# A change to a kernel

A Trainium2 kernel in raw Bass. Each change is traced through the code before it is run; then its result is given, and at the end why.

## The inputs

From the reference program:

~~~python
D_MODEL = 1024
BATCH = 1
SEQ = 512
DEPTH = 1
DEC_BATCH = 8
DEC_SEQ = 8
PAST_LEN = 1024
PAGE_SIZE = 128
MIX_WIDTH = D_MODEL
ATTN_WIDTH = MIX_WIDTH // 2
LRU_WIDTH = MIX_WIDTH - ATTN_WIDTH
N_HEADS = 4
V_DIM = ATTN_WIDTH // N_HEADS
QK_DIM = V_DIM // 2
N_LRU_BLOCKS = 8
LRU_BLOCK = LRU_WIDTH // N_LRU_BLOCKS
CONV_W = 4
LRU_C = 8.0
IN_WIDTH = 3 * ATTN_WIDTH + 2 * LRU_WIDTH
N_GROUPS = 4
EXPERTS_PER_GROUP = 8
N_EXPERTS = N_GROUPS * EXPERTS_PER_GROUP
TOP_K = 2
D_EXPERT = D_MODEL // 4
Q_BLOCK = 128
LN_EPS = 1e-5
DEEPNORM_ALPHA = (2 * DEPTH) ** 0.25
DEEPNORM_BETA = (8 * DEPTH) ** -0.25
kernel_name = 'hymba_diffattn_rglru_hmoe_step'
F32 = jnp.float32
~~~

The reference program's inputs, by name, type and shape:

~~~text
x_prompt: float32 [1, 512, 1024]
x_sample: float32 [8, 8, 1024]
cache_k: float32 [1, 80, 128, 4, 128]
cache_v: float32 [1, 80, 128, 4, 128]
state_h: float32 [1, 8, 512]
state_conv: float32 [1, 8, 3, 512]
page_table: int32 [8, 8]
w_in: float32 [1, 1024, 2560]
lambda_q1: float32 [1, 64]
lambda_k1: float32 [1, 64]
lambda_q2: float32 [1, 64]
lambda_k2: float32 [1, 64]
subln_g: float32 [1, 128]
conv_w: float32 [1, 4, 512]
conv_b: float32 [1, 512]
w_rg_a: float32 [1, 8, 64, 64]
b_rg_a: float32 [1, 8, 64]
w_rg_x: float32 [1, 8, 64, 64]
b_rg_x: float32 [1, 8, 64]
lru_lambda: float32 [1, 512]
w_out: float32 [1, 1024, 1024]
ln1_g: float32 [1, 1024]
ln1_b: float32 [1, 1024]
w_group_router: float32 [1, 1024, 4]
b_group_router: float32 [1, 4]
w_expert_router: float32 [1, 1024, 32]
b_expert_router: float32 [1, 32]
w_gate_e: float32 [1, 32, 1024, 256]
w_up_e: float32 [1, 32, 1024, 256]
w_down_e: float32 [1, 32, 256, 1024]
ln2_g: float32 [1, 1024]
ln2_b: float32 [1, 1024]
~~~

## The kernel

This version passes the check below. Parts that the changes do not touch are left out, as marked.

~~~python
from contextlib import ExitStack
import concourse.bass as bass
from concourse import mybir
F32, I32 = mybir.dt.float32, mybir.dt.int32
BF16, F16 = mybir.dt.bfloat16, mybir.dt.float16
ALU, ACT, AX = mybir.AluOpType, mybir.ActivationFunctionType, mybir.AxisListType
P = 128
D, SEQ, NB, SD, PAST, PAGE = 1024, 512, 8, 8, 1024, 128
NPG = PAST // PAGE
TS = NB * SD
T = SEQ + TS
NT = (T + P - 1) // P
KD = D // P
NH, W = 4, 512
IN_W = 5 * W
NBLK, BLK = 8, 64
HALF = T // 2
XSEG = SEQ + 3
SSEG = SD + 3
XLW = XSEG + NB * SSEG
NG, EPG, NE, FE = 4, 8, 32, 256
CAP = 64
RING = 3
FIRST_X = 3
PAIR0 = NE // 2
PAIRS = PAIR0 + 9
NPAIR = PAIRS + 1
ROUND0, ROUNDS = PAIR0 // RING, PAIRS // RING
TAB0 = 2 * RING * (ROUND0 - 1)
NEXTRA = 2 * PAIRS - NE
I_PAIRS, I_TAB = 0, 1
I_FULL = I_TAB + 2 * PAIRS - TAB0
I_REST, I_PREV = I_FULL + 1, I_FULL + RING
MOREQ = 8
SPARE = 2048
ALPHA, EPS, LRU_C = 2.0 ** 0.25, 1e-5, 8.0
LAM_INIT = 0.8 - 0.6
NEG = -1e30
GUW, DW = 2 * KD * FE, 2 * D
TILEW = GUW + DW
A_XT = 0
A_V = 0
A_XL = 4608
A_LRU = A_XL + 4 * XLW + 4
A_TMP = A_XL
A_KT, A_PE, A_PT, A_V1 = A_XL, A_XL + 4 * 1152, A_XL + 6 * 1152, A_XL + 7 * 1152
A_VN = 18560
A_BD = A_VN + NT * W
A_STG = A_BD + 2 * 4 * P
A_MSK = A_STG + 4 * W
A_WIN = 2 * 2 * TILEW
A_CAT = A_WIN + 2 * KD * W
A_KN = A_CAT + KD * T
A_QD = A_KN + NH * T
A_MOE = RING * 2 * TILEW
A_X1T = A_MOE
A_QZ = A_QD + NB * NH * 32
A_RT = A_X1T + KD * T
A_X = A_QZ + NH * 2 * SEQ
A_MORE = A_X - 4 * D
A_LN = A_X + NT * D
A_SM = A_LN + 2 * D
A_END = 53180
DVE_SUMS = 2
def build(nc, A, O):
    es = ExitStack()
    with es:
        def sem(name):
            return es.enter_context(nc.semaphore(name))
        arena = es.enter_context(nc.sbuf_tensor("arena", [P, A_END], F32))
        ps = es.enter_context(nc.psum_tensor("ps", [P, 8, 512], F32))
        x1_dram = nc.dram_tensor("x1_rows", (2 * T, D), F32, kind="Internal").ap()
        y_rows = nc.dram_tensor("y_rows", (2 * T, D), F32, kind="Internal").ap()
        def area(at, *dims):
            n = 1
            for d in dims:
                n *= d
            v = arena[:, at:at + n]
            if len(dims) == 2:
                v = v.rearrange("p (a b) -> p a b", b=dims[1])
            if len(dims) == 3:
                v = v.rearrange("p (a b c) -> p a b c", b=dims[1], c=dims[2])
            return v
        top = [A_SM]
        def small(*dims):
            n = 1
            for d in dims:
                n *= d
            at = top[0]
            top[0] += n
            assert top[0] <= A_END, top[0]
            return area(at, *dims)
        rtop = [A_RT]
        def rtemp(*dims):
            n = 1
            for d in dims:
                n *= d
            at = rtop[0]
            rtop[0] += n
            assert rtop[0] <= A_X, rtop[0]
            return area(at, *dims)
        xT = area(A_XT, KD, T)
        win = [area(A_WIN + i * KD * W, KD, W) for i in range(2)]
# ... lines 104 to 112 left out
        A_SPARE = A_X
        assert A_SPARE + TILEW <= A_LN + D
        lng, lnb = area(A_LN, D), area(A_LN + D, D)
        kstage = area(A_STG, 2, W)
        rows_in = area(A_STG + 2 * W, W)
# ... lines 118 to 130 left out
        def pages(*parts):
            return [area(at + g * W, W) for at, n in parts for g in range(n)]
        kpages = [pages((A_WIN + NPG * W, 8)), pages((A_QZ + NH * SEQ, 4), (A_V1 + NPG * W, 3), (A_BD + W, 1)), pages((A_WIN, 8))]
        vpages = [pages((A_V1, 8)), pages((A_V, 8)), pages((A_KN, 4), (A_VN, 4))]
# ... lines 135 to 138 left out
        pT = area(A_PT, 9, P)
        osm = [area(A_STG + i * P, P) for i in range(2)]
        oTs = area(A_STG + 2 * P, NB, 32)
        oTq = area(A_STG + 2 * W, NB, 32)
        oTr = area(A_STG + 3 * W, NB, 32)
        wout = area(A_WIN, KD, D)
        x1T = area(A_X1T, KD, T)
        xg = [area(A_MOE, D), area(A_MORE, D), area(A_MORE + D, D)]
        xTm = area(A_MOE + D, KD, P)
        sg = [area(A_MOE + 2 * D + i * P, P) for i in range(2)]
        hid = [area(A_MOE + 2 * D + (2 + i) * P, P) for i in range(2)]
        hT = [area(A_MOE + 2 * D + (4 + i) * P, P) for i in range(2)]
        ysb = [area(at, D) for at in (A_MOE + 2 * D + 6 * P, A_MORE + 2 * D, A_MORE + 3 * D)]
        assert A_MOE + 2 * D + 6 * P + 2 * W <= A_MORE
        yg = area(0, NT, 2, D)
        diag = area(A_MOE, 2 * NT, P)
        out2 = area(2 * NT * D, NT, D)
        sqr = area(3 * NT * D, 2, D)
        assert (3 * NT + 2) * D <= A_MOE
        ident = small(P)
        qcur = small(NH, 32)
        prm = small(4, 40)
        ends = small(4, 36)
        cl = small(4, 4)
        g08 = small(1)
        lex = small(4, 1)
        parti, partf = small(1).bitcast(I32), small(1)
        sc = small(32)
        mx, sm, rc = small(2, 2, NH), small(2, 2, NH), small(2, 2, NH)
        st = small(12)
        mv = small(NT, 2)
# ... lines 170 to 174 left out
        icur, jcur = small(RING).bitcast(I32), small(RING).bitcast(I32)
        wgt = small(2, NT)
        nhalf = small(NT)
        pw = small(NT)
        ssum, nmean, ssq, rstd2 = [small(NT) for _ in range(4)]
        eps2 = small(1)
        wr, rbias = rtemp(KD, NG + NE), rtemp(NG + NE)
        run, more, before, upto = rtemp(NE), rtemp(NE), rtemp(NE), rtemp(NE)
# ... lines 183 to 190 left out
        L = rtemp(NT, NG + NE)
# ... lines 192 to 202 left out
        at = A_X1T + 2 * NT * P
        assert A_MOE + D <= at
        pairoh = area(at, 2 * NT, NPAIR)
        cmp8 = area(at + 2 * NT * NPAIR, 2 * NT, NPAIR)
# ... lines 207 to 209 left out
        at = A_RT - NEXTRA * (NE + 1)
        assert at >= A_MOE + 2 * D + 6 * P + 2 * W
        xsel, xexp = area(at, NEXTRA, NE), area(at + NEXTRA * NE, NEXTRA)
        assert RING == 3 and I_PREV < 48 and 2 * T // (CAP + 1) <= NEXTRA
# ... lines 214 to 241 left out
        s_lgt = sem("logits_psum")
        s_ln2 = sem("ln2_params_in")
        s_re = sem("route_exp_in"); s_rx = sem("route_exp"); s_oh = sem("choice_onehots"); s_rk = sem("ranks_psum")
        s_ab = sem("slot_onehots"); s_tab = sem("slot_table_psum"); s_idx = sem("slot_table_ready"); s_xinfo = sem("further_experts"); s_info = sem("routing_done")
        s_wgu = [[sem(f"w_gate_up{i}_{u}") for u in range(2)] for i in range(RING)]
        s_wd = [[sem(f"w_down{i}_{u}") for u in range(2)] for i in range(RING)]
        s_wsp = sem("spare_slot_weights");
        s_gi = sem("gather_index"); s_gx = [sem(f"rows_gathered{i}") for i in range(RING)]; s_xt = sem("rows_transposed")
        s_xa = sem("xTm_half0"); s_xd = sem("xTm_half1")
        s_gu = [sem(f"gate_up{i}") for i in range(2)]; s_sg = [sem(f"silu{i}") for i in range(2)]
        s_h = [sem(f"hidden{i}") for i in range(2)]; s_ht = [sem(f"hidden_T{i}") for i in range(2)]
        s_hc = [sem(f"hT_ready{i}") for i in range(2)]; s_y = sem("down")
        s_yc = sem("y_copied"); s_yd = [sem(f"y_stored{i}") for i in range(RING)]
        s_yi = sem("store_index")
        s_diag = sem("weights_on_diagonals"); s_yw = sem("rows_weighed")
        s_yg = [sem(f"y_gathered{i}") for i in range(NT)]
        s_mv2 = sem("ln2_mean"); s_sq2 = sem("ln2_squares")
        s_turn = sem("pool_turns"); s_sturn = sem("sync_turns")
        s_fin = sem("result_ready"); s_res = sem("result_stored")
        def rows(t):
            return P if t < NT - 1 else TS
        XL, GL, Q, K_, V_ = 3, 4, 0, 1, 2
        ORDER = [XL, Q, K_, V_, GL]
        w_in = A["w_in"][0]
        STEPS = []
        for i in range(NT - 1):
            n = min(NH, W // ((i + 1) * P))
            STEPS += [(i, range(h, h + n)) for h in range(0, NH, n)]
        ends_tile = [max(n for n, (j, _) in enumerate(STEPS) if j == i) for i in range(NT - 1)]
        def tile_ended(n, after):
            return ends_tile.index(n - after) if n - after in ends_tile else None
        def moe_pairs(engine):
            return engine.value_load(info[0:1, I_PAIRS:I_PAIRS + 1], min_val=PAIR0, max_val=PAIRS)
        def full_rounds(engine, further=0):
            return engine.value_load(info[0:1, I_FULL:I_FULL + 1], min_val=ROUND0, max_val=(PAIRS - further) // RING)
        def moe_size(engine):
            return full_rounds(engine), [engine.value_load(info[0:1, I_REST + n:I_REST + n + 1], min_val=0, max_val=1) for n in range(RING - 1)]
        block = es.enter_context(nc.Block())
        @block.sync
        def _(sp):
            def load_x(t):
                if t < NT - 1:
                    sp.dma_start(x[:, t, :], A["x_prompt"][0, t * P:(t + 1) * P, :]).then_inc(s_x[t], 16)
                else:
                    sp.dma_start(x[0:TS, t, :], A["x_sample"].rearrange("b s d -> (b s) d")).then_inc(s_x[t], 16)
            def load_w(n, cols, done):
                src = w_in[:, ORDER[n] * W:(ORDER[n] + 1) * W].rearrange("(k p) n -> p k n", p=P)
                sp.dma_start(win[n % 2][:, :, cols], src[:, :, cols]).then_inc(done, 16)
# ... lines 290 to 303 left out
            def keys(b):
                at = [sp.value_load(ptab[0:1, bass.ds(b * NPG + g, 1)], min_val=0, max_val=n_phys - 1) for g in range(NPG)]
                if b == 0:
                    sp.wait_ge(s_pj, 25)
                elif b == 1:
                    sp.wait_ge(s_ends, 1)
                elif b == 2:
                    sp.wait_ge(s_pj, 33)
                else:
                    sp.wait_ge(s_ktp[1], 4 * (b - 2))
                for g in range(NPG):
                    sp.dma_start(kpages[b % 3][g], ck[bass.ds(at[g] * PAGE, PAGE), :]).then_inc(s_kin[b % 3], 16)
# ... lines 316 to 330 left out
            def load_gate_up(e, at, done):
                sp.dma_start(arena[:, at:at + GUW // 2], wg[bass.ds(e * D, D), :].rearrange("(p k) f -> p (k f)", p=P)).then_inc(done, 16)
                sp.dma_start(arena[:, at + GUW // 2:at + GUW], wu[bass.ds(e * D, D), :].rearrange("(p k) f -> p (k f)", p=P)).then_inc(done, 16)
            def load_down(e, at, done):
                sp.dma_start(area(at, 2, D), wd[bass.ds(e * FE, FE), :].rearrange("(a p) d -> p a d", p=P)).then_inc(done, 16)
# ... lines 336 to 350 left out
            def next_pair(prev, slot, expert, parts=(0, 1)):
                experts = [expert(u) for u in range(2)]
                for u in parts:
                    sp.wait_ge(s_gu[u], RING * prev + slot + 1)
                    sp.sem_inc(s_sturn, 1)
                    load_gate_up(experts[u], (2 * slot + u) * TILEW, s_wgu[slot][u])
                for u in parts:
                    sp.wait_ge(s_y, RING * prev + slot + 1)
                    sp.sem_inc(s_sturn, 1)
                    load_down(experts[u], (2 * slot + u) * TILEW + GUW, s_wd[slot][u])
# ... lines 361 to 371 left out
            def from_table(prev, slot):
                next_pair(prev, slot, lambda u: sp.value_load(
                    info[0:1, bass.ds(2 * RING * (prev - (ROUND0 - 2)) + 2 * slot + u + I_TAB, 1)], min_val=0, max_val=NE - 1))
# ... lines 375 to 380 left out
            for slot in range(RING - 1):
                with sp.If(rest[slot] > 0):
                    from_table(sp.value_load(info[0:1, I_PREV:I_PREV + 1], min_val=ROUND0 - 1, max_val=(PAIRS - slot - 1) // RING - 1), slot)
            sp.dma_start(x[:, 0:NT - 1, :], x1_dram[0:SEQ].rearrange("(t p) d -> p t d", p=P)).then_inc(s_ln2, 16)
            sp.dma_start(x[0:TS, NT - 1, :], x1_dram[SEQ:T]).then_inc(s_ln2, 16)
            sp.dma_start(lng, A["ln2_g"][0:1, :].to_broadcast([P, D])).then_inc(s_ln2, 16)
            sp.dma_start(lnb, A["ln2_b"][0:1, :].to_broadcast([P, D])).then_inc(s_ln2, 16)
            for slot in range(RING):
                sp.wait_ge(s_yd[slot], 16 * full + 16 * rest[slot] if slot < RING - 1 else 16 * full)
            sp.sem_inc(s_sturn, 1)
            for t in range(NT):
                r = rows(t)
                sp.dma_start(yg[0:r, t], y_rows.rearrange("(k n) d -> n k d", k=2)[t * P:t * P + r]).then_inc(s_yg[t], 16)
            for t in range(NT):
                sp.wait_ge(s_fin, t + 1)
                if t < NT - 1:
                    sp.dma_start(O["y_prompt"][0, t * P:(t + 1) * P, :], out2[:, t, :]).then_inc(s_res, 16)
                else:
                    sp.dma_start(O["y_sample"].rearrange("b s d -> (b s) d"), out2[0:TS, t, :]).then_inc(s_res, 16)
            sp.wait_ge(s_res, 16 * NT)
        @block.gpsimd
        def _(q):
            def pool_link(ins, state=[0]):
                state[0] += 1
                ins.then_inc(s_pch, 1)
                q.wait_ge(s_pch, state[0])
# ... lines 407 to 440 left out
            def values(b, ready):
                at = [q.value_load(ptab[0:1, bass.ds(b * NPG + g, 1)], min_val=0, max_val=n_phys - 1) for g in range(NPG)]
                ready()
                for g_ in range(NPG):
                    q.dma_start(vpages[b % 3][g_], cv[bass.ds(at[g_] * PAGE, PAGE), :]).then_inc(s_vin[b % 3], 16)
            for t in range(NT):
# ... lines 447 to 449 left out
                else:
                    dst = O["k_sample"][0].rearrange("b s h d -> (b s) (h d)")
                q.dma_start(dst, kstage[0:rows(t), t % 2, :]).then_inc(s_kout[t % 2], 16)
            q.wait_ge(s_pev[0], 26)
            q.wait_ge(s_pev[1], 24)
# ... lines 455 to 458 left out
            def row_scale(i):
                q.wait_ge(s_var, i + 1)
                g.tensor_tensor(ss, ss, nhalf[:, 0:NH], ALU.pow).then_inc(s_rs, 1)
# ... lines 462 to 470 left out
            def query(b):
                q.wait_ge(s_sc, b)
                q.wait_ge(s_cst, 3)
                g.tensor_copy(qcur, qd[:, b, :, :] if isinstance(b, int) else
                              arena[:, bass.ds(A_QD + b * (NH * 32), NH * 32)].rearrange("p (h c) -> p h c", h=NH)).then_inc(s_qc, 1)
# ... lines 476 to 483 left out
            def tails_free():
                q.wait_ge(s_pvp, len(STEPS))
                q.wait_ge(s_dc, 2)
                q.wait_ge(s_out, 16 * 6)
# ... lines 488 to 499 left out
            def gather(slot, j):
                if isinstance(j, int):
                    q.sem_inc(s_gi, 1)
                    rows_at = idx[:, j:j + 1]
                else:
                    g.tensor_copy(icur[:, slot:slot + 1], idx[:, bass.ds(j, 1)]).then_inc(s_gi, 1)
                    q.wait_ge(s_gi, j + 1)
                    rows_at = icur[:, slot:slot + 1]
                q.sem_inc(s_turn, 1)
                q.indirect_dma_start(out=xg[slot], out_offset=None, in_=x1_dram, in_offset=bass.IndirectOffsetOnAxis(ap=rows_at, axis=0),
                                     bounds_check=2 * T - 1, oob_is_err=False).then_inc(s_gx[slot], 16)
            def next_gather(prev, slot):
                q.wait_ge(s_xt, 2 * (RING * prev + slot) + 2)
                q.wait_ge(s_gx[slot], 16 * prev + 16)
                q.wait_ge(s_info, 1)
                gather(slot, RING * prev + RING + slot)
            def store(r, slot):
# ... lines 517 to 528 left out
                q.indirect_dma_start(out=y_rows, out_offset=bass.IndirectOffsetOnAxis(ap=rows_at, axis=0), in_=ysb[slot], in_offset=None,
                                     bounds_check=2 * T - 1, oob_is_err=False).then_inc(s_yd[slot], 16)
            gather(0, 0)
            q.wait_ge(s_info, 1)
# ... lines 533 to 536 left out
            def last_full(further):
                return q.value_load(info[0:1, I_PREV:I_PREV + 1], min_val=ROUND0 - 1, max_val=(PAIRS - further) // RING - 1)
# ... lines 539 to 554 left out
        def o_transpose(pe, i):
            pe.wait_ge(s_on, i + 1)
            if i:
                pe.wait_ge(s_oe, i)
            for h in range(NH):
                last = nc.tensor.transpose(ps[:, 7, h * P:(h + 1) * P], osb[i % 2][:, h, :], ident)
            last.then_inc(s_ot, 1)
        @block.tensor
        def _(pe):
            mm, tr = nc.tensor.matmul, nc.tensor.transpose
            pe.wait_ge(s_cst, 1)
            def x_transpose(t):
                pe.wait_ge(s_x[t], 16)
                for half in range(2):
                    if t:
                        pe.wait_ge(s_xe[half], t)
                    for kk in range(4):
                        k = 4 * half + kk
                        last = tr(ps[:, 4 + half, kk * P:kk * P + rows(t)], x[0:rows(t), t, k * P:(k + 1) * P], ident[0:rows(t), 0:rows(t)])
                    last.then_inc(s_xtp, 1)
# ... lines 575 to 577 left out
            def bank_free():
                n = unit[0]
                unit[0] += 1
                if n >= 2:
                    pe.wait_ge(s_pev[n % 2], 2 * (n // 2))
                return 2 * (n % 2)
            def k_rows(t):
                if t >= 2:
                    pe.wait_ge(s_kc, t - 1)
                for h in range(NH):
                    last = tr(ps[0:rows(t), 4 + t % 2, h * P:(h + 1) * P], kTn[:, h, t * P:t * P + rows(t)], ident)
                last.then_inc(s_kt, 1)
# ... lines 590 to 647 left out
            def gate_half(c):
                m, h = c // 2, c % 2
                if c == 0:
                    pe.wait_ge(s_win[0], 80)
                else:
                    pe.wait_ge(s_pev[1], 24 + c)
                for k in range(KD):
                    last = mm(ps[:, 5, 0:HALF], win[0][:, k, m * P:(m + 1) * P], xT[:, k, h * HALF:(h + 1) * HALF], start=k == 0, stop=k == KD - 1)
                last.then_inc(s_pj, 1)
            def ends_rows():
                pe.wait_ge(s_pev[1], 32)
                pe.wait_ge(s_ends, 1)
                for t in range(4):
                    last = tr(ps[0:36, 5, t * P:(t + 1) * P], ends[:, t, :], ident)
                last.then_inc(s_endp, 1)
            def scores(n):
                i, heads = STEPS[n]
                w = (i + 1) * P
                if n >= 2:
                    pe.wait_ge(s_exp, n - 1)
                for j, h in enumerate(heads):
                    for m in range(2):
                        half = slice(64 * m, 64 * m + 64)
                        last = mm(ps[:, 2 * (n % 2) + m, j * w:(j + 1) * w], qs[half, h, i * P:(i + 1) * P], kTn[half, h, 0:w], start=True, stop=True)
                last.then_inc(s_sp, 1)
            def transposes(n):
                i, heads = STEPS[n]
                pe.wait_ge(s_w, n + 1)
                if n:
                    pe.wait_ge(s_wc, n)
                for kt in range(len(heads) * (i + 1)):
                    last = tr(ps[:, 4, kt * P:(kt + 1) * P], wdiff[n % 2][:, kt * P:(kt + 1) * P], ident)
                last.then_inc(s_wt, 1)
            def values(n):
                i, heads = STEPS[n]
                pe.wait_ge(s_wc, n + 1)
                if heads[0] == 0 and i:
                    pe.wait_ge(s_oc, i)
                for j, h in enumerate(heads):
                    for kt in range(i + 1):
                        at = j * (i + 1) + kt
                        last = mm(ps[:, 6, h * P:(h + 1) * P], wT[n % 2][:, at * P:(at + 1) * P], vn[:, kt, h * P:(h + 1) * P],
                                  start=kt == 0, stop=kt == i)
                last.then_inc(s_pvp, 1)
# ... lines 692 to 709 left out
            pe.wait_ge(s_wc, len(STEPS))
            def keys_transpose(b, u, g, first=False):
                if g == 0:
                    pe.wait_ge(s_kin[b % 3], 16 * NPG * (b // 3 + 1))
                if not (first and g < 2):
                    pe.wait_ge(s_ktc[g % 2], 4 * b + g // 2)
                for h in range(NH):
                    last = tr(ps[:, 3 + g % 2, h * P:(h + 1) * P], kpages[b % 3][g][:, h * P:(h + 1) * P], ident)
                last.then_inc(s_ktp[g % 2], 1)
            def sample_scores(b):
                pe.wait_ge(s_qc, b + 1)
                pe.wait_ge(s_ktc[0], 4 * b + 4)
                pe.wait_ge(s_ktc[1], 4 * b + 4)
                pe.wait_ge(s_exs, b)
                pe.wait_ge(s_cst, 3)
                for c in range(3):
                    for h in range(NH):
                        last = mm(ps[32 * h:32 * h + 32, c, 0:384], qcur[:, h, :], kT[:, h, c * 384:(c + 1) * 384], start=True, stop=True)
                last.then_inc(s_sc, 1)
            def probs_transpose(b, u, grp):
                k0, k1 = ((0, 4), (4, 8), (8, 9))[grp]
                if grp == 0:
                    pe.wait_ge(s_exs, b + 1)
                if grp == 2:
                    pe.wait_ge(s_pta, 2 * b + 1)
                for kt in range(k0, k1):
                    last = tr(ps[:, 5 + grp % 2, (kt - k0) * P:(kt - k0 + 1) * P], pes[u][:, kt, :], ident)
                last.then_inc(s_ptp, 1)
# ... lines 738 to 750 left out
            def combine(b, u):
                pe.wait_ge(s_os, b + 1)
                if not (isinstance(b, int) and b == 0):
                    pe.wait_ge(s_oct, b)
                mm(ps[:, 7, 256:288], osm[u], sel, start=True, stop=True).then_inc(s_cmb, 1)
            def sample(b, u, first=False, last=False):
                if not last:
                    keys_transpose(b + 1, 1 - u, 0)
# ... lines 759 to 783 left out
            def first_tile(half):
                ks = range(KD // 2 * half, KD // 2 * (half + 1))
                pe.wait_ge(s_wo[half], 16)
                for h in range(2):
                    for k in ks:
                        last = mm(ps[:, 3 + h, :], cat[:, k, 0:P], wout[:, k, h * W:(h + 1) * W], start=k == 0, stop=k == KD - 1)
                return last
# ... lines 791 to 799 left out
            def squares():
                pe.wait_ge(s_lc, 5)
                pe.wait_ge(s_sq, 1)
                mm(ps[:, 6, 0:NB * 32], ones, oTq.rearrange("p b c -> p (b c)"), start=True, stop=True).then_inc(s_sqm, 1)
            def x1_transpose(t):
                pe.wait_ge(s_x1, t + 1)
                for half in range(2):
                    if t:
                        pe.wait_ge(s_x1e[half], t)
                    for kk in range(4):
                        k = 4 * half + kk
                        last = tr(ps[:, 4 + half, kk * P:kk * P + rows(t)], x[0:rows(t), t, k * P:(k + 1) * P], ident[0:rows(t), 0:rows(t)])
                    last.then_inc(s_x1t, 1)
            def logits(t):
                if t == 0:
                    pe.wait_ge(s_rt, 64)
                for h in range(2):
                    pe.wait_ge(s_x1e[h], t + 1)
                for k in range(KD):
                    last = mm(ps[0:rows(t), 6, t * 36:t * 36 + 36], x1T[:, k, t * P:t * P + rows(t)], wr[:, k, :], start=k == 0, stop=k == KD - 1)
                last.then_inc(s_lgt, 1)
# ... lines 821 to 848 left out
            def keep_running(n):
                for _ in range(n):
                    mm(ps[:, 7, :], ident, lnb[:, 0:W], start=True, stop=True)
# ... lines 852 to 870 left out
            def rows_transpose(r, slot):
                pe.wait_ge(s_gx[slot], 16 * r + 16)
                for half in range(2):
                    for kk in range(4):
                        k = 4 * half + kk
                        last = tr(ps[:, 2 + half, kk * P:(kk + 1) * P], xg[slot].rearrange("p (c k) -> p k c", k=KD)[:, k, :], ident)
                    last.then_inc(s_xt, 1)
            rows_transpose(0, 0)
            def pair(r, slot):
                j = RING * r + slot
                pe.wait_ge(s_xa, j + 1)
                pe.wait_ge(s_xd, j + 1)
                spare = isinstance(j, int) and j == RING
                at = [A_SPARE if spare and u == 0 else (2 * slot + u) * TILEW for u in range(2)]
                for u in range(2):
                    if spare and u == 0:
                        pe.wait_ge(s_wsp, 48)
                    else:
                        pe.wait_ge(s_wgu[slot][u], 32 * r + 32)
                    gu = area(at[u], 2, KD, FE)
                    pe.wait_ge(s_info, 1)
                    for k in range(KD):
                        for fh in range(2):
                            last = mm(ps[fh * 64:fh * 64 + 64, u, 0:256], xTm[:, k, u * CAP:(u + 1) * CAP], gu[:, :, k, fh * P:(fh + 1) * P],
                                      start=k == 0, stop=k == KD - 1)
                    last.then_inc(s_gu[u], 1)
                def hidden_transpose(u):
                    pe.wait_ge(s_h[u], j + 1)
                    tr(ps[:, (4, 7)[u], 0:P], hid[u], ident).then_inc(s_ht[u], 1)
                hidden_transpose(0)
                rows_transpose(r if slot < RING - 1 else r + 1, (slot + 1) % RING)
                hidden_transpose(1)
                for u in range(2):
                    pe.wait_ge(s_hc[u], j + 1)
                    if not (spare and u == 0):
                        pe.wait_ge(s_wd[slot][u], 16 * r + 16)
                dn = [area(at[u] + GUW, 2, D) for u in range(2)]
                if not (isinstance(j, int) and j == 0):
                    pe.wait_ge(s_yc, j)
                pe.wait_ge(s_info, 1)
                for fh in range(2):
                    for dh in range(2):
                        for u in range(2):
                            last = mm(ps[u * 64:u * 64 + 64, 5 + dh, :], hT[u][:, fh * CAP:(fh + 1) * CAP], dn[u][:, fh, dh * W:(dh + 1) * W],
                                      start=fh == 0, stop=fh == 1)
                last.then_inc(s_y, 1)
            for r in range(2):
                for slot in range(RING):
                    pair(r, slot)
            full, rest = moe_size(pe)
            with pe.Fori(2, full) as r:
                for slot in range(RING):
                    pair(r, slot)
            for slot in range(RING - 1):
                with pe.If(rest[slot] > 0):
                    pair(full_rounds(pe, slot + 1), slot)
            pe.wait_ge(s_diag, 1)
            for _ in range(10):
                mm(ps[:, 7, :], ident, diag[:, 0:4, :].rearrange("p a b -> p (a b)"), start=True, stop=True)
            for t in range(DVE_SUMS, NT):
                r = rows(t)
                pe.wait_ge(s_yg[t], 16)
                if t >= DVE_SUMS + 2:
                    pe.wait_ge(s_mv2, t - 1)
                for h in range(2):
                    for k in range(2):
                        last = mm(ps[0:r, 2 * (t % 2) + h, :], diag[0:r, k * NT + t, 0:r], yg[0:r, t, k, h * W:(h + 1) * W], start=k == 0, stop=k == 1)
                last.then_inc(s_yw, 1)
        @block.scalar
        def _(act):
            a = nc.scalar
            def x_half(t, half, dst, src_sem, count, done):
                act.wait_ge(src_sem, count)
                a.copy(dst[:, 4 * half:4 * half + 4, t * P:t * P + rows(t)],
                       ps[:, 4 + half, :].rearrange("p (k c) -> p k c", k=4)[:, :, 0:rows(t)]).then_inc(done, 1)
            for t in range(NT):
                x_half(t, 1, xT, s_xtp, 2 * t + 2, s_xe[1])
            act.wait_ge(s_win[1], 16)
            act.dma_start(ptab[0:1, 0:NB * NPG], A["page_table"].rearrange("b n -> (b n)").unsqueeze(0)).then_inc(s_pt, 16)
            for n, name in enumerate(("lambda_q1", "lambda_k1", "lambda_q2", "lambda_k2")):
                act.dma_start(lamv[:, n, :], A[name][0:1, :].to_broadcast([P, BLK])).then_inc(s_ln1, 16)
            act.dma_start(g08, A["subln_g"][0].unsqueeze(1)).then_inc(s_ln1, 16)
            act.dma_start(lng, A["ln1_g"][0:1, :].to_broadcast([P, D])).then_inc(s_ln1, 16)
            act.dma_start(lnb, A["ln1_b"][0:1, :].to_broadcast([P, D])).then_inc(s_ln1, 16)
            act.wait_ge(s_le, 1)
# ... lines 956 to 966 left out
            for m in range(8):
# ... lines 968 to 970 left out
                for h in range(2):
                    a.activation(dst[:, m // 2, h * HALF:(h + 1) * HALF], ps[:, b + h, 0:HALF], ACT.Sigmoid,
                                 bias=prm[:, m // 2, 5 + m % 2:6 + m % 2]).then_inc(s_pev[(unit + m) % 2], 1)
            act.wait_ge(s_lam, 1)
            for n in range(2):
                act.wait_ge(s_pev[n], 16)
            for t in range(4):
                a.activation(th[:, t, :], rg[:, t, :], ACT.Tanh, scale=cl[:, t, 0:1]).then_inc(s_th, 1)
                act.wait_ge(s_th, 2 * t + 1)
                a.activation(rg[:, t, :], rg[:, t, :], ACT.Exp, scale=cl[:, t, 0:1]).then_inc(s_th, 1)
            unit = 16
            for m in range(4):
# ... lines 983 to 986 left out
                if m == 1:
                    act.wait_ge(s_m2, 1)
                    a.activation(th, th, ACT.Sqrt).then_inc(s_mult, 1)
            unit = 20
            for t in range(NT):
# ... lines 992 to 1000 left out
                if t >= 2:
                    act.wait_ge(s_kout[t % 2], 16 * (t // 2))
                a.copy(kstage[0:rows(t), t % 2, :], ps[0:rows(t), 4 + t % 2, :]).then_inc(s_kc, 1)
            act.wait_ge(s_dc, 1)
            a.activation(sc[:, 4:6], sc[:, 0:2], ACT.Exp).then_inc(s_lex, 1)
            def gate_half_out(c):
                if c == 0:
                    act.wait_ge(s_ends, 1)
                act.wait_ge(s_pj, 26 + c)
                a.copy(glr[:, c // 2, c % 2 * HALF:(c % 2 + 1) * HALF], ps[:, 5, 0:HALF]).then_inc(s_pev[1], 1)
            def ends_rows_out():
                act.wait_ge(s_endp, 1)
                a.copy(ends_out[0:36, :], ps[0:36, 5, :]).then_inc(s_endc, 1)
            def gelu():
                act.wait_ge(s_pev[1], 32)
                a.activation(glr, glr, ACT.Gelu_apprx_tanh).then_inc(s_gelu, 1)
            def exps(n):
                i, heads = STEPS[n]
                w = (i + 1) * P
                act.wait_ge(s_mxp, n + 1)
                if n >= 2:
                    act.wait_ge(s_w, n - 1)
                for m in range(2):
                    for j in range(len(heads)):
                        last = a.activation(pexp[n % 2][:, m, j * w:(j + 1) * w], ps[:, 2 * (n % 2) + m, j * w:(j + 1) * w], ACT.Exp,
                                            bias=mx[:, n % 2, m, j:j + 1], accum_out=sm[:, n % 2, m, j:j + 1])
                last.then_inc(s_exp, 1)
            def o_out(i):
                act.wait_ge(s_ot, i + 1)
                a.activation(cat[:, 0:NH, i * P:(i + 1) * P], ps[:, 7, :].rearrange("p (h c) -> p h c", h=NH), ACT.Copy,
                             scale=g08[:, 0:1]).then_inc(s_oe, 1)
            def weights_out(n):
                i, heads = STEPS[n]
                w = len(heads) * (i + 1) * P
                act.wait_ge(s_wt, n + 1)
                if n >= 2:
                    act.wait_ge(s_pvp, n - 1)
                a.copy(wT[n % 2][:, 0:w], ps[:, 4, 0:w]).then_inc(s_wc, 1)
# ... lines 1039 to 1062 left out
            def probs(b, grp):
                act.wait_ge(s_ptp, 3 * b + grp + 1)
                act.wait_ge(s_cst, 3)
                act.wait_ge(s_pvs, b)
                k0, k1 = ((0, 4), None, (8, 9))[grp]
                a.copy(pT[:, k0:k1, :], ps[:, 5, 0:(k1 - k0) * P].rearrange("p (k c) -> p k c", c=P)).then_inc(s_pta, 1)
            def keys_out(b, g):
                act.wait_ge(s_ktp[0], 4 * b + g // 2 + 1)
                act.wait_ge(s_sc, b)
                a.copy(kT[:, :, g * P:(g + 1) * P], ps[:, 3, :].rearrange("p (h c) -> p h c", h=NH)).then_inc(s_ktc[0], 1)
            def sample(b, u, last=False):
                if not last:
                    keys_out(b + 1, 0)
                act.wait_ge(s_mxs, b + 1)
                a.activation(pes[u].rearrange("p (c k) j -> p c (k j)", c=3), ps[:, 0:3, 0:384], ACT.Exp,
                             bias=coef[:, u:u + 1], accum_out=coef[:, 2 + u:3 + u]).then_inc(s_exs, 1)
                if last:
                    gelu()
# ... lines 1081 to 1091 left out
            for b in range(1, NB - 1):
                sample(b, b % 2)
            sample(NB - 1, 1, last=True)
            act.wait_ge(s_sq, 2)
            a.activation(oTr, oTr, ACT.Sqrt).then_inc(s_srs, 1)
            def x1_half(t):
                x_half(t, 1, x1T, s_x1t, 2 * t + 2, s_x1e[1])
# ... lines 1099 to 1110 left out
            def x_rows(j):
                act.wait_ge(s_xt, 2 * j + 1)
                act.wait_ge(s_info, 1)
                a.copy(xTm[:, 0:4, :].rearrange("p k c -> p (k c)"), ps[:, 2, :]).then_inc(s_xa, 1)
            x_rows(0)
            def pair(r, slot):
                j = RING * r + slot
                for u in range(2):
                    act.wait_ge(s_gu[u], j + 1)
                    a.activation(sg[u], ps[:, u, 0:P], ACT.Silu).then_inc(s_sg[u], 1)
                x_rows(j + 1)
                act.wait_ge(s_y, j + 1)
                if not isinstance(r, int):
                    act.wait_ge(s_yd[slot], 16 * r)
                act.wait_ge(s_info, 1)
                a.copy(ysb[slot], ps[:, 5:7, :].rearrange("p a b -> p (a b)")).then_inc(s_yc, 1)
            for slot in range(RING):
                pair(0, slot)
            with act.Fori(1, full) as r:
                for slot in range(RING):
                    pair(r, slot)
            for slot in range(RING - 1):
                with act.If(rest[slot] > 0):
                    pair(full_rounds(act, slot + 1), slot)
            for t in range(NT):
                r = rows(t)
                act.wait_ge(s_mv2, t + 1)
                a.activation(sqr[0:r, t % 2, :], x[0:r, t, :], ACT.Square, bias=nmean[0:r, t:t + 1], accum_out=ssq[0:r, t:t + 1]).then_inc(s_sq2, 1)
                act.wait_ge(s_sq2, 2 * t + 1)
                a.activation(rstd2[0:r, t:t + 1], ssq[0:r, t:t + 1], ACT.Sqrt, scale=1.0 / D, bias=eps2[0:r, :]).then_inc(s_sq2, 1)
        @block.vector
        def _(dve):
            v = nc.vector
            cnt = [0]
            def link(ins):
                cnt[0] += 1
                ins.then_inc(s_ch, 1)
                dve.wait_ge(s_ch, cnt[0])
            def x_half(t, dst, src_sem, count, done):
                dve.wait_ge(src_sem, count)
                v.tensor_copy(dst[:, 0:4, t * P:t * P + rows(t)],
                              ps[:, 4, :].rearrange("p (k c) -> p k c", k=4)[:, :, 0:rows(t)]).then_inc(done, 1)
            for t in range(NT):
                x_half(t, xT, s_xtp, 2 * t + 1, s_xe[0])
            dve.wait_ge(s_rows, 1)
# ... lines 1156 to 1246 left out
            def maxima(n):
                i, heads = STEPS[n]
                w = len(heads) * (i + 1) * P
                dve.wait_ge(s_sp, n + 1)
                sps = ps[:, 2 * (n % 2):2 * (n % 2) + 2, 0:w].rearrange("p m (h c) -> p m h c", h=len(heads))
                diagonal = sps[:, :, :, i * P:]
                link(v.tensor_tensor(diagonal, diagonal, dmask.unsqueeze(1).unsqueeze(1).broadcast_to([P, 2, len(heads), P]), ALU.add))
                link(v.tensor_reduce(mx[:, n % 2, :, 0:len(heads)], sps, AX.X, ALU.max, negate=True))
                dve.sem_inc(s_mxp, 1)
# ... lines 1256 to 1271 left out
            def squares(i):
                dve.wait_ge(s_oc, i + 1)
                link(v.tensor_tensor(osq, osb[i % 2], osb[i % 2], ALU.mult))
                link(v.tensor_reduce(ss, osq, AX.X, ALU.add))
                v.tensor_scalar(ss, ss, 1.0 / P, EPS, ALU.mult, ALU.add).then_inc(s_var, 1)
            def norm(i):
                dve.wait_ge(s_rs, i + 1)
                v.tensor_tensor(osb[i % 2], osb[i % 2], ss.unsqueeze(2).broadcast_to([P, NH, P]), ALU.mult).then_inc(s_on, 1)
# ... lines 1280 to 1298 left out
            PER = 2
            def chain(b, ins):
                step[0] += 1
                ins.then_inc(s_sch, 1)
                dve.wait_ge(s_sch, PER * b + (step[0] - 1) % PER + 1)
            def keys_out(b, g):
                dve.wait_ge(s_ktp[1], 4 * b + g // 2 + 1)
                dve.wait_ge(s_sc, b)
                v.tensor_copy(kT[:, :, g * P:(g + 1) * P], ps[:, 4, :].rearrange("p (h c) -> p h c", h=NH)).then_inc(s_ktc[1], 1)
            def combined_out(b):
                dve.wait_ge(s_cmb, b + 1)
                dve.wait_ge(s_cst, 3)
                v.tensor_copy(oTs[:, b, :], ps[:, 7, 256:288]).then_inc(s_oct, 1)
            def normalised(b, u):
                dve.wait_ge(s_pvs, b + 1)
                dve.wait_ge(s_cst, 3)
                v.tensor_scalar(osm[u], ps[:, 7, 0:P], sc[:, 10 + u:11 + u], None, ALU.mult).then_inc(s_os, 1)
            def sample(b, u, first=False, last=False):
                dve.wait_ge(s_sc, b + 1)
                dve.wait_ge(s_cst, 3)
# ... lines 1319 to 1321 left out
                dve.wait_ge(s_cst, 3)
                v.tensor_reduce(coef[:, u:u + 1], ps[:, 0:3, 0:384], AX.XY, ALU.max, negate=True).then_inc(s_mxs, 1)
                if not last:
                    keys_out(b + 1, 1)
# ... lines 1326 to 1375 left out
            def stats(t, done):
                r = rows(t)
                v.bn_stats(st[0:r, 0:6], x[0:r, t, 0:512])
                link(v.bn_stats(st[0:r, 6:12], x[0:r, t, 512:D]))
                link(v.bn_aggr(mv[0:r, t, :], st[0:r, :]))
                v.tensor_scalar(pw[0:r, t:t + 1], mv[0:r, t, 1:2], EPS, None, ALU.add).then_inc(done, 1)
            def tile(t):
                r = rows(t)
# ... lines 1384 to 1418 left out
            def over(ap, m):
                return ap.unsqueeze(2).broadcast_to([P, ap.shape[1], m])
            def under(ap, n):
                return ap.unsqueeze(1).broadcast_to([P, n, ap.shape[1]])
            def first_max(src, n, out_max, onehot, tmp, first):
                link(v.tensor_reduce(out_max, src, AX.X, ALU.max))
                link(v.tensor_tensor(tmp, src, over(out_max, n), ALU.is_equal))
                link(v.tensor_scalar(tmp, tmp, -1000.0, None, ALU.mult))
                link(v.tensor_tensor(tmp, tmp, under(io128f[:, 0:n], NT), ALU.add))
                link(v.tensor_reduce(first, tmp, AX.X, ALU.min))
                link(v.tensor_tensor(onehot, tmp, over(first, n), ALU.is_equal))
# ... lines 1430 to 1474 left out
            link(v.tensor_tensor(m1, m1, m2, ALU.mult))
            link(v.reciprocal(wgt[:, 0, :], m1))
            link(v.tensor_tensor(wgt[:, 1, :], wgt[:, 0, :], rexp[:, :, NG], ALU.mult))
            size = cmp8.rearrange("p a b -> p (a b)")
            evens, third = size[:, 0:PAIRS - PAIR0], size[:, 16:20]
# ... lines 1480 to 1495 left out
            def x_rows(j):
                dve.wait_ge(s_xt, 2 * j + 2)
                dve.wait_ge(s_info, 1)
                v.tensor_copy(xTm[:, 4:8, :].rearrange("p k c -> p (k c)"), ps[:, 3, :]).then_inc(s_xd, 1)
# ... lines 1500 to 1502 left out
            link(v.tensor_scalar(xexp, xexp, float(NE - 1), None, ALU.min))
            link(v.tensor_copy(info[:, I_TAB + NE - TAB0:I_FULL], xexp))
            dve.sem_inc(s_xinfo, 1)
            with dve.Fori(0, pairs) as j:
                for u in range(2):
                    dve.wait_ge(s_sg[u], j + 1)
                    v.tensor_tensor(hid[u], ps[:, u, P:2 * P], sg[u], ALU.mult).then_inc(s_h[u], 1)
                dve.wait_ge(s_ht[0], j + 1)
                v.tensor_copy(hT[0], ps[:, 4, 0:P]).then_inc(s_hc[0], 1)
                x_rows(j + 1)
                dve.wait_ge(s_ht[1], j + 1)
                v.tensor_copy(hT[1], ps[:, 7, 0:P]).then_inc(s_hc[1], 1)
            dve.wait_ge(s_y, pairs)
            dve.wait_ge(s_xa, pairs + 1)
            for n in range(2 * NT):
                last = v.tensor_scalar(diag[:, n, :], ident, wgt[:, n // NT, n % NT:n % NT + 1], None, ALU.mult)
            last.then_inc(s_diag, 1)
            dve.wait_ge(s_ln2, 64)
            link(v.tensor_scalar(x[:, 0:DVE_SUMS, :], x[:, 0:DVE_SUMS, :], ALPHA, None, ALU.mult))
            link(v.memset(eps2, EPS))
            def centre(t):
                r = rows(t)
                last = v.tensor_scalar(nmean[0:r, t:t + 1], ssum[0:r, t:t + 1], -1.0 / D, None, ALU.mult)
                last.then_inc(s_mv2, 1)
            def gain(t):
                r = rows(t)
                dve.wait_ge(s_mv2, t + 1)
                link(v.scalar_tensor_tensor(out=out2[0:r, t, :], in0=x[0:r, t, :], scalar=nmean[0:r, t:t + 1], in1=lng[0:r, :], op0=ALU.add, op1=ALU.mult))
            def close(t):
                r = rows(t)
                dve.wait_ge(s_sq2, 2 * t + 2)
                link(v.reciprocal(rstd2[0:r, t:t + 1], rstd2[0:r, t:t + 1]))
                v.scalar_tensor_tensor(out=out2[0:r, t, :], in0=out2[0:r, t, :], scalar=rstd2[0:r, t:t + 1], in1=lnb[0:r, :],
                                       op0=ALU.mult, op1=ALU.add).then_inc(s_fin, 1)
            for t in range(NT):
                r = rows(t)
                if t < DVE_SUMS:
                    dve.wait_ge(s_yg[t], 16)
                    for k in range(2):
                        link(v.scalar_tensor_tensor(out=x[:, t, :], in0=yg[:, t, k, :], scalar=wgt[:, k, t:t + 1], in1=x[:, t, :],
                                                    op0=ALU.mult, op1=ALU.add, accum_out=ssum[:, t:t + 1] if k else None))
                else:
                    dve.wait_ge(s_yw, t - DVE_SUMS + 1)
                    link(v.scalar_tensor_tensor(out=x[0:r, t, :], in0=x[0:r, t, :], scalar=ALPHA,
                                                in1=ps[0:r, 2 * (t % 2):2 * (t % 2) + 2, :].rearrange("p a b -> p (a b)"),
                                                op0=ALU.mult, op1=ALU.add, accum_out=ssum[0:r, t:t + 1]))
                centre(t)
                if t:
                    close(t - 1)
                gain(t)
            close(NT - 1)
_INS = ['x_prompt', 'x_sample', 'cache_k', 'cache_v', 'state_h', 'state_conv', 'page_table',
        'w_in', 'lambda_q1', 'lambda_k1', 'lambda_q2', 'lambda_k2', 'subln_g',
        'conv_w', 'conv_b', 'w_rg_a', 'b_rg_a', 'w_rg_x', 'b_rg_x', 'lru_lambda', 'w_out',
        'ln1_g', 'ln1_b', 'w_group_router', 'b_group_router', 'w_expert_router', 'b_expert_router',
        'w_gate_e', 'w_up_e', 'w_down_e', 'ln2_g', 'ln2_b']
_OUTS = [('y_prompt', (1, SEQ, D)), ('y_sample', (NB, SD, D)),
         ('k_prompt', (1, 1, SEQ, NH, P)), ('v_prompt', (1, 1, SEQ, NH, P)),
         ('h_prompt', (1, 1, W)), ('conv_prompt', (1, 1, 3, W)),
         ('k_sample', (1, NB, SD, NH, P)), ('v_sample', (1, NB, SD, NH, P)),
         ('h_sample', (1, NB, W)), ('conv_sample', (1, NB, 3, W))]
def kernel(**inputs):
    import numpy as _np
    import concourse.bacc as _bacc
    from concourse import mybir as _mybir
    from concourse.bass_utils import run_bass_kernel_spmd as _run
    nc = _bacc.Bacc("TRN2", target_bir_lowering=False, num_devices=1)
    arrays, ins, outs = {}, {}, {}
    for name in _INS:
        a = _np.ascontiguousarray(inputs[name])
        arrays[f"in_{name}_dram"] = a
        ins[name] = nc.dram_tensor(f"in_{name}_dram", a.shape, _mybir.dt.from_np(a.dtype), kind="ExternalInput").ap()
    for name, shape in _OUTS:
        outs[name] = nc.dram_tensor(f"out_{name}_dram", shape, _mybir.dt.float32, kind="ExternalOutput").ap()
    build(nc, ins, outs)
    r = _run(nc, [arrays], core_ids=[0])
    return tuple(r.results[0][f"out_{name}_dram"] for name, _ in _OUTS)
~~~

## The check

Each version is built for the chip and then run in the instruction-level simulator with its race detector on. The run must end, and the outputs must be finite and agree with the reference within bounds. A version can fail by a data race, a semaphore race, a deadlock, NaN or inf, wrong values, a read of memory that it has not written, or a refusal by the build. The simulator fills memory that was never written with NaN and refuses most reads of bytes that still belong to an earlier tile.

## Change 1, to the kernel above

~~~diff
--- before.py
+++ after.py
@@ -61,7 +61,6 @@
 A_LN = A_X + NT * D
 A_SM = A_LN + 2 * D
 A_END = 53180
-DVE_SUMS = 2
 def build(nc, A, O):
     es = ExitStack()
     with es:
@@ -151,7 +150,7 @@
         ysb = [area(at, D) for at in (A_MOE + 2 * D + 6 * P, A_MORE + 2 * D, A_MORE + 3 * D)]
         assert A_MOE + 2 * D + 6 * P + 2 * W <= A_MORE
         yg = area(0, NT, 2, D)
-        diag = area(A_MOE, 2 * NT, P)
+        diag, adiag = area(A_MOE, 2 * NT, P), area(A_MOE + 2 * NT * P, P)
         out2 = area(2 * NT * D, NT, D)
         sqr = area(3 * NT * D, 2, D)
         assert (3 * NT + 2) * D <= A_MOE
@@ -255,7 +254,7 @@
         s_yi = sem("store_index")
         s_diag = sem("weights_on_diagonals"); s_yw = sem("rows_weighed")
         s_yg = [sem(f"y_gathered{i}") for i in range(NT)]
-        s_mv2 = sem("ln2_mean"); s_sq2 = sem("ln2_squares")
+        s_mv2 = sem("ln2_mean"); s_sq2 = sem("ln2_squares"); s_sum = sem("row_sums")
         s_turn = sem("pool_turns"); s_sturn = sem("sync_turns")
         s_fin = sem("result_ready"); s_res = sem("result_stored")
         def rows(t):
@@ -925,17 +924,27 @@
                 with pe.If(rest[slot] > 0):
                     pair(full_rounds(pe, slot + 1), slot)
             pe.wait_ge(s_diag, 1)
+            pe.wait_ge(s_ln2, 64)
+            def residual(t):
+                r = rows(t)
+                for h in range(2):
+                    mm(ps[0:r, 2 * (t % 4) + h, :], adiag[0:r, 0:r], x[0:r, t, h * W:(h + 1) * W], start=True, stop=False)
+            residual(0)
+            residual(1)
             for _ in range(10):
                 mm(ps[:, 7, :], ident, diag[:, 0:4, :].rearrange("p a b -> p (a b)"), start=True, stop=True)
-            for t in range(DVE_SUMS, NT):
+            for t in range(NT):
                 r = rows(t)
                 pe.wait_ge(s_yg[t], 16)
-                if t >= DVE_SUMS + 2:
-                    pe.wait_ge(s_mv2, t - 1)
+                if t == NT - 1:
+                    pe.wait_ge(s_sum, 1)
+                    residual(t)
                 for h in range(2):
                     for k in range(2):
-                        last = mm(ps[0:r, 2 * (t % 2) + h, :], diag[0:r, k * NT + t, 0:r], yg[0:r, t, k, h * W:(h + 1) * W], start=k == 0, stop=k == 1)
+                        last = mm(ps[0:r, 2 * (t % 4) + h, :], diag[0:r, k * NT + t, 0:r], yg[0:r, t, k, h * W:(h + 1) * W], start=False, stop=k == 1)
                 last.then_inc(s_yw, 1)
+                if t + 2 < NT - 1:
+                    residual(t + 2)
         @block.scalar
         def _(act):
             a = nc.scalar
@@ -1132,12 +1141,22 @@
             for slot in range(RING - 1):
                 with act.If(rest[slot] > 0):
                     pair(full_rounds(act, slot + 1), slot)
-            for t in range(NT):
+            def total(t):
+                return ps[0:rows(t), 2 * (t % 4):2 * (t % 4) + 2, :].rearrange("p a b -> p (a b)")
+            def sums(t):
+                r = rows(t)
+                act.wait_ge(s_yw, t + 1)
+                a.activation(x[0:r, t, :], total(t), ACT.Copy, accum_out=ssum[0:r, t:t + 1]).then_inc(s_sum, 1)
+            def spread(t):
                 r = rows(t)
                 act.wait_ge(s_mv2, t + 1)
+                act.wait_ge(s_sum, t + 1)
                 a.activation(sqr[0:r, t % 2, :], x[0:r, t, :], ACT.Square, bias=nmean[0:r, t:t + 1], accum_out=ssq[0:r, t:t + 1]).then_inc(s_sq2, 1)
-                act.wait_ge(s_sq2, 2 * t + 1)
-                a.activation(rstd2[0:r, t:t + 1], ssq[0:r, t:t + 1], ACT.Sqrt, scale=1.0 / D, bias=eps2[0:r, :]).then_inc(s_sq2, 1)
+                act.wait_ge(s_sq2, 3 * t + 1)
+                a.activation(rstd2[0:r, t:t + 1], ssq[0:r, t:t + 1], ACT.Sqrt, scale=1.0 / D, bias=eps2[0:r, :]).then_inc(s_sq2, 2)
+            for t in range(NT):
+                sums(t)
+                spread(t)
         @block.vector
         def _(dve):
             v = nc.vector
@@ -1515,42 +1534,29 @@
             dve.wait_ge(s_y, pairs)
             dve.wait_ge(s_xa, pairs + 1)
             for n in range(2 * NT):
-                last = v.tensor_scalar(diag[:, n, :], ident, wgt[:, n // NT, n % NT:n % NT + 1], None, ALU.mult)
-            last.then_inc(s_diag, 1)
+                v.tensor_scalar(diag[:, n, :], ident, wgt[:, n // NT, n % NT:n % NT + 1], None, ALU.mult)
+            v.tensor_scalar(adiag, ident, ALPHA, None, ALU.mult).then_inc(s_diag, 1)
+            link(v.memset(eps2, EPS))
             dve.wait_ge(s_ln2, 64)
-            link(v.tensor_scalar(x[:, 0:DVE_SUMS, :], x[:, 0:DVE_SUMS, :], ALPHA, None, ALU.mult))
-            link(v.memset(eps2, EPS))
             def centre(t):
                 r = rows(t)
-                last = v.tensor_scalar(nmean[0:r, t:t + 1], ssum[0:r, t:t + 1], -1.0 / D, None, ALU.mult)
-                last.then_inc(s_mv2, 1)
+                dve.wait_ge(s_sum, t + 1)
+                v.tensor_scalar(nmean[0:r, t:t + 1], ssum[0:r, t:t + 1], -1.0 / D, None, ALU.mult).then_inc(s_mv2, 1)
             def gain(t):
                 r = rows(t)
                 dve.wait_ge(s_mv2, t + 1)
-                link(v.scalar_tensor_tensor(out=out2[0:r, t, :], in0=x[0:r, t, :], scalar=nmean[0:r, t:t + 1], in1=lng[0:r, :], op0=ALU.add, op1=ALU.mult))
+                link(v.scalar_tensor_tensor(out=out2[0:r, t, :], in0=x[0:r, t, :],
+                                            scalar=nmean[0:r, t:t + 1], in1=lng[0:r, :], op0=ALU.add, op1=ALU.mult))
             def close(t):
                 r = rows(t)
-                dve.wait_ge(s_sq2, 2 * t + 2)
+                dve.wait_ge(s_sq2, 3 * t + 3)
                 link(v.reciprocal(rstd2[0:r, t:t + 1], rstd2[0:r, t:t + 1]))
                 v.scalar_tensor_tensor(out=out2[0:r, t, :], in0=out2[0:r, t, :], scalar=rstd2[0:r, t:t + 1], in1=lnb[0:r, :],
                                        op0=ALU.mult, op1=ALU.add).then_inc(s_fin, 1)
             for t in range(NT):
-                r = rows(t)
-                if t < DVE_SUMS:
-                    dve.wait_ge(s_yg[t], 16)
-                    for k in range(2):
-                        link(v.scalar_tensor_tensor(out=x[:, t, :], in0=yg[:, t, k, :], scalar=wgt[:, k, t:t + 1], in1=x[:, t, :],
-                                                    op0=ALU.mult, op1=ALU.add, accum_out=ssum[:, t:t + 1] if k else None))
-                else:
-                    dve.wait_ge(s_yw, t - DVE_SUMS + 1)
-                    link(v.scalar_tensor_tensor(out=x[0:r, t, :], in0=x[0:r, t, :], scalar=ALPHA,
-                                                in1=ps[0:r, 2 * (t % 2):2 * (t % 2) + 2, :].rearrange("p a b -> p (a b)"),
-                                                op0=ALU.mult, op1=ALU.add, accum_out=ssum[0:r, t:t + 1]))
                 centre(t)
-                if t:
-                    close(t - 1)
                 gain(t)
-            close(NT - 1)
+                close(t)
 _INS = ['x_prompt', 'x_sample', 'cache_k', 'cache_v', 'state_h', 'state_conv', 'page_table',
         'w_in', 'lambda_q1', 'lambda_k1', 'lambda_q2', 'lambda_k2', 'subln_g',
         'conv_w', 'conv_b', 'w_rg_a', 'b_rg_a', 'w_rg_x', 'b_rg_x', 'lru_lambda', 'w_out',
~~~

### Trace

1. The hunks.
- `DVE_SUMS` is removed.
- New `adiag` at `A_MOE + 2*NT*P`, 128 words.
- New semaphore `s_sum`.
- PE: waits on `s_ln2`. `residual(t)` opens a group `adiag.T @ x[t]` in banks `2*(t%4)+h`. The `diag @ yg` matmuls become `start=False` for all five tiles. The `s_mv2` wait is replaced by `s_sum >= 1` at t=4.
- ACT: `sums(t)` copies PSUM into `x[t]` with `accum_out=ssum` and increments `s_sum`. `spread(t)` counts `s_sq2` in threes.
- DVE: writes `adiag`, and `s_diag` moves onto that write. The scaling and summing go. The loop becomes centre, gain, close.

2. Constants. T=576, NT=5, `rows(4)`=64. TILEW=4096+2048=6144 and A_MOE=36864. `diag` covers 36864..38144 and `adiag` covers 38144..38272. A_X1T = A_MOE, so `pairoh` also starts at `A_X1T + 2*NT*P` = 38144. `xg[0]` is 36864..37888 and `xTm` is 37888..38912.

3. Is `adiag` still in use when DVE writes it? It lies inside `xTm`, in chunk k=2 (37888+256), which belongs to the ACT half `xTm[:, 0:4, :]`.
- The last ACT write is `x_rows(pairs)`, met by `dve.wait_ge(s_xa, pairs + 1)`.
- The PE reads of `xTm` are the gate/up matmuls, ahead of the matmul that increments `s_y`. The Trainium skill (PSUM — Partial Sum Buffer) states that matmuls start and complete in program order, so `dve.wait_ge(s_y, pairs)` covers them.
- `pairoh` is routing data. Its readers are in left-out lines.

No printed access to these bytes is left unordered.

4. `s_diag` now rides on the `adiag` write. In the passing code it rode on the last of ten `diag` writes, so nine earlier writes already depended on the last instruction's increment. The VectorE queue is strict FIFO per the skill's PSUM page, and the reader is another engine waiting on the last instruction's completion. No DVE instruction here reads another's output. PE reads `adiag` and `diag` only after `pe.wait_ge(s_diag, 1)`.

5. `x` for `residual`. It is loaded by two DMAs which, with `lng` and `lnb`, give four increments of 16. `pe.wait_ge(s_ln2, 64)` is the full count. For t=4 only rows 0:64 are loaded, and `x[0:r, t, ...]` reads only those. The operands are fp32 SBUF with K=M=r and N=512, so the output fits one bank.

6. Banks by tile: t=0 uses 0,1; t=1 uses 2,3; t=2 uses 4,5; t=3 uses 6,7; t=4 uses 0,1.

PE order:
- residual(0), residual(1), ten warm-up matmuls on bank 7
- y0, residual(2) (2<4), y1, residual(3) (3<4)
- y2 (4<4 false), y3
- at t=4: wait `s_sum>=1`, residual(4), y4

Each tile is opened once with `start=True` and closed at k=1. Open groups sit in different banks, and a start clears bits only in its own bank. The warm-up on bank 7 precedes residual(3), whose `start=True` overwrites it. The sum is ALPHA·x + w0·y0 + w1·y1, as before.

7. Are the earlier readers of each bank finished before its residual?
- Banks 0,1: ACT Silu precedes DVE `hid` through `s_sg`, and `hid` precedes the `diag` writes on DVE. PE also waited `s_h[u]` in the last pair.
- Bank 2: ACT `x_rows(pairs)`, covered by `s_xa >= pairs+1` before `s_diag`.
- Banks 3, 4, 7: read by DVE copies inside the `Fori`, ahead of the instruction carrying `s_diag`.
- Banks 5,6: the last reader is ACT `a.copy(ysb[slot], ps[:, 5:7, :]...).then_inc(s_yc, 1)` of the last pair.

PE waits `s_yc` only up to j = pairs−1 inside `pair`. The passing tail used only banks 0–3 and 7, so banks 5 and 6 are the new exposure.

8. Is that copy ordered before residual(2) writes bank 5? residual(2) comes after `pe.wait_ge(s_yg[0], 16)`. The sync queue issues the `yg` loads only after `sp.wait_ge(s_yd[slot], 16*full + 16*rest[slot] ...)` for every slot, that is, after every store has completed. Each store is the `indirect_dma_start(... in_=ysb[slot] ...).then_inc(s_yd[slot], 16)`, whose source is what the copy writes. The wait in front of it in `store` is in left-out lines and is not guessed at. The printed lines show a store whose only source is written by that copy, inside code the change does not touch. The chain is copy, store, `s_yd`, `yg` load, `s_yg[0]`, residual(2). residual(3) on bank 6 comes later still, and neither is issued before the `s_yg[0]` wait.

9. Reuse of banks 0,1 at t=4. ACT `sums(0)` reads them and increments `s_sum` on completion. PE waits `s_sum >= 1` before residual(4). While ACT reads tile t, PE writes other banks: for t=1 it reads 2,3 while PE is on 4–7 or 0,1. DVE no longer touches PSUM in the tail, so no bank has two engines at once.

10. The ACT overwrite of `x[t]`. PE's read of `x[t]` in residual(t) precedes y_t, which increments `s_yw` to t+1, and `sums` waits for that. ACT has no `s_ln2` wait, but PE's wait carries through `s_yw`. residual(4) reads `x[4]` before `sums(4)` writes it. `total(t)` spans two banks, 1024 fp32 values, within ScalarE's PSUM free-size limit of 4K. `accum_out` appears with Exp and Square in the passing code. The Trainium skill (ScalarE activation tables: per-element evaluation and per-set limits) says the accumulator output works the same whichever table is read. It does not say whether the builder restricts Copy with an accumulator.

11. Counts, by hand.
- t=0: `sums` makes `s_sum`=1. `centre` waits 1, reads `ssum`, makes `s_mv2`=1. Square waits `s_mv2`≥1 and `s_sum`≥1 (the same-engine read of `x`) and makes `s_sq2`=1. Sqrt waits 1 and adds 2, giving 3. `close(0)` waits 3.
- t=2: Square brings 6 to 7, the wait is 3·2+1=7, Sqrt brings 9, `close` waits 9.
- t=4: 13, then 15.

Every waited value is one the semaphore actually takes, reached by a single increment. The skill's overview lists compute increments of 1. An increment of 2 from ACT is a small builder risk; the skill shows no refusal of it.

12. DVE neighbours.
- `gain` waits `s_mv2` for `nmean`, and reads `x[t]` after `s_sum`.
- `close` reads `out2` after `gain`'s `link`, and reads `rstd2` after its own `link`.
- `eps2` is linked before `centre(0)`, so it reaches Sqrt through `s_mv2`.
- `out2` (10240..15360) and `sqr` (15360..17408) overlay expert weights. Their writes follow `s_yw`, which follows every expert matmul.
- `sqr[t%2]` rewrites are separated by the `s_sq2` self-wait.

13. Any cycle? PE at t=4 needs `sums(0)`, which needs only y0. ACT needs `centre(t)`, which follows `close(t-1)`, which needs Sqrt(t−1), already issued. All waits can be met.

14. Weighing. No fault follows from the printed lines. The riskiest new access is residual(2)/(3) writing banks 5 and 6 after the last `ysb` copy. It is closed by `pe.wait_ge(s_yg[t], 16)` at t=0, behind `sp.wait_ge(s_yd[slot], ...)`. What remains is possible builder objection to Copy with `accum_out` or to the increment of 2. The version is expected to pass.

Verdict before the run: it passes the check (chance of passing: 77 in 100).

### Result

The version passed the check.

## Why change 1 passed

A near version failed with a data race:

~~~text
PsumBankConflict: PSUM bank conflict (core 0): Activation READ(ps) and the earlier DVE READ(ps) both use PSUM bank 0, partitions 0-31, and nothing orders them: the earlier instruction is DVE instruction #536 and engine Activation is only synchronized with DVE instructions through #535.
[cut]
~~~

From that version to this one:

~~~diff
--- before.py
+++ after.py
@@ -938,6 +938,5 @@
                 pe.wait_ge(s_yg[t], 16)
                 if t == NT - 1:
-                    pe.wait_ge(s_fin, 1)
-                    pe.wait_ge(s_sq2, 3)
+                    pe.wait_ge(s_sum, 1)
                     residual(t)
                 for h in range(2):
@@ -1148,9 +1147,10 @@
                 r = rows(t)
                 act.wait_ge(s_yw, t + 1)
-                a.activation(sqr[0:r, 0, :], total(t), ACT.Copy, accum_out=ssum[0:r, t:t + 1]).then_inc(s_sum, 1)
+                a.activation(x[0:r, t, :], total(t), ACT.Copy, accum_out=ssum[0:r, t:t + 1]).then_inc(s_sum, 1)
             def spread(t):
                 r = rows(t)
                 act.wait_ge(s_mv2, t + 1)
-                a.activation(sqr[0:r, 1, :], total(t), ACT.Square, bias=nmean[0:r, t:t + 1], accum_out=ssq[0:r, t:t + 1]).then_inc(s_sq2, 1)
+                act.wait_ge(s_sum, t + 1)
+                a.activation(sqr[0:r, t % 2, :], x[0:r, t, :], ACT.Square, bias=nmean[0:r, t:t + 1], accum_out=ssq[0:r, t:t + 1]).then_inc(s_sq2, 1)
                 act.wait_ge(s_sq2, 3 * t + 1)
                 a.activation(rstd2[0:r, t:t + 1], ssq[0:r, t:t + 1], ACT.Sqrt, scale=1.0 / D, bias=eps2[0:r, :]).then_inc(s_sq2, 2)
@@ -1546,5 +1546,5 @@
                 r = rows(t)
                 dve.wait_ge(s_mv2, t + 1)
-                link(v.scalar_tensor_tensor(out=out2[0:r, t, :], in0=ps[0:r, 2 * (t % 4):2 * (t % 4) + 2, :].rearrange("p a b -> p (a b)"),
+                link(v.scalar_tensor_tensor(out=out2[0:r, t, :], in0=x[0:r, t, :],
                                             scalar=nmean[0:r, t:t + 1], in1=lng[0:r, :], op0=ALU.add, op1=ALU.mult))
             def close(t):
~~~

The easiest place to break was PSUM in the tail: once TensorE forms the whole sum in banks `2 * (t % 4) + h`, both `Square` on ScalarE and `gain` on VectorE need it, and both are released by the same wait, `s_mv2 >= t + 1`, with nothing between them. The line that keeps it right is `a.activation(x[0:r, t, :], total(t), ACT.Copy, accum_out=...)`: one ScalarE read empties the banks into `x`, and both later readers take SBUF. `pe.wait_ge(s_sum, 1)` then suffices before `residual(4)` reopens banks 0 and 1.

In the near version the copy went to `sqr[0:r, 0, :]`, `Square` read `total(t)` and `gain` read `ps[0:r, 2 * (t % 4):...]`. For t=0 both read banks 0 and 1. The message names an Activation read and an earlier DVE read of bank 0, with Activation synchronized through #535 and the read at #536: likely `centre(0)`, which increments `s_mv2`, and `gain(0)` behind it.

The rule comes from the Trainium skill (PSUM — Partial Sum Buffer): two engines on one bank and quadrant at once collide, read against read included, and the readers mostly get wrong data. The message agrees. In the kernel before the change only VectorE read these banks in the tail, and `Square` read `x`.

The trace in hindsight. Step 9 decided it: "DVE no longer touches PSUM in the tail", with `s_sum >= 1` ahead of `residual(4)`; this is the place the near version broke. Step 14 ranked banks 5 and 6 as riskiest instead. The pass settles step 10's doubt on Copy with `accum_out` and step 11's on the increment of 2 for the build and the simulator; on the chip, not run. Step 8 rested on the left-out wait in `store`, and step 3 on left-out readers of `pairoh`; the race detector raised neither.

To carry over. When a change moves a sum into PSUM and both ScalarE and VectorE need it, list every reader of each bank, reads included. Check that one engine copies it out, or that a semaphore orders the two reads rather than releasing both together.
